# A change to a kernel

A Trainium2 kernel in raw Bass. Each change is traced through the code before it is run; then its result is given, and at the end why.

## The inputs

From the reference program:

~~~python
D_MODEL = 1024
BATCH = 1
SEQ = 1024
DEPTH = 1
HEAD_DIM = 64
SWA_Q_HEADS = 8
SWA_KV_HEADS = 2
SWA_GROUP = SWA_Q_HEADS // SWA_KV_HEADS
WINDOW = 128
SWA_BLOCK = 128
DIFF_HEADS = 4
DIFF_QBLOCK = 128
ROPE_THETA = 10000.0
N_EXPERTS = 32
TOP_K = 4
D_FF = D_MODEL
SWIGLU_LIMIT = 7.0
SWIGLU_ALPHA = 1.702
MOE_BLOCK = 128
RMS_EPS = 1e-5
SWA_Q_W = SWA_Q_HEADS * HEAD_DIM
SWA_KV_W = SWA_KV_HEADS * HEAD_DIM
DIFF_QK_W = DIFF_HEADS * 2 * HEAD_DIM
DIFF_V_W = DIFF_HEADS * 2 * HEAD_DIM
IN_SPLITS = (SWA_Q_W, SWA_KV_W, SWA_KV_W, DIFF_QK_W, DIFF_QK_W, DIFF_V_W, D_MODEL, D_MODEL)
IN_WIDTH = sum(IN_SPLITS)
kernel_name = "hybrid_swa_sink_diffattn_gated_moe"
_drawn_inputs = setup_inputs
def setup_inputs(seed: int = 0) -> dict:
    key = jax.random.key(seed)
    ks = jax.random.split(key, 22)
    n = lambda k, shape, s: jax.random.normal(k, shape, jnp.float32) * s
    L, D, E, F = DEPTH, D_MODEL, N_EXPERTS, D_FF
    return {
        "x": n(ks[0], (BATCH, SEQ, D), 1.0),
        "attn_norm_g": 1.0 + n(ks[1], (L, D), 0.01),
        "w_in": n(ks[2], (L, D, IN_WIDTH), D ** -0.5),
        "b_in": n(ks[3], (L, IN_WIDTH), 0.02),
        "swa_sinks": n(ks[4], (L, SWA_Q_HEADS), 0.5),
        "diff_lambda_q1": n(ks[5], (L, HEAD_DIM), 0.1),
        "diff_lambda_k1": n(ks[6], (L, HEAD_DIM), 0.1),
        "diff_lambda_q2": n(ks[7], (L, HEAD_DIM), 0.1),
        "diff_lambda_k2": n(ks[8], (L, HEAD_DIM), 0.1),
        "diff_subln_g": 1.0 + n(ks[9], (L, 2 * HEAD_DIM), 0.01),
        "w_swa_out": n(ks[10], (L, SWA_Q_W, D), SWA_Q_W ** -0.5),
        "w_diff_out": n(ks[11], (L, DIFF_V_W, D), DIFF_V_W ** -0.5),
        "w_o": n(ks[12], (L, D, D), D ** -0.5),
        "ffn_norm_g": 1.0 + n(ks[13], (L, D), 0.01),
        "router_w": n(ks[14], (L, D, E), D ** -0.5),
        "router_b": n(ks[15], (L, E), 0.01),
        "w1": n(ks[16], (L, E, D, 2 * F), D ** -0.5),
        "b1": n(ks[17], (L, E, 2 * F), 0.01),
        "w2": n(ks[18], (L, E, F, D), F ** -0.5),
        "b2": n(ks[19], (L, E, D), 0.01),
        "final_norm_g": 1.0 + n(ks[20], (D,), 0.01),
    }
def setup_inputs(seed=0):
    import zlib
    import numpy as np
    out = dict(_drawn_inputs(seed))
    spreads = {}
    factors = {'swa_sinks': 7.391,
     'diff_lambda_q1': 29.08,
     'diff_subln_g': 7.894,
     'b1': 8.0,
     'b2': 46.537,
     'final_norm_g': 200.0,
     'ffn_norm_g': 2.922,
     'router_b': 8.872}
    for name, (base, spread) in spreads.items():
        noise = np.random.default_rng([zlib.crc32(name.encode()), seed]).standard_normal(out[name].shape)
        drawn = base * np.exp(spread * noise) if base else spread * noise
        out[name] = __import__('jax').numpy.asarray(drawn.astype(out[name].dtype))
    for name, factor in factors.items():
        out[name] = (out[name] * factor).astype(out[name].dtype)
    return out
~~~

## The kernel

This version passes the check below. Parts that the changes do not touch are left out, as marked.

~~~python
import numpy as np
from contextlib import ExitStack
import concourse.bass as bass
from concourse import mybir
F32 = mybir.dt.float32
BF16 = mybir.dt.bfloat16
I32 = mybir.dt.int32
U32 = mybir.dt.uint32
ALU = mybir.AluOpType
ACT = mybir.ActivationFunctionType
AX = mybir.AxisListType
P = 128
D = 1024
S = 1024
NT = S // P
KD = D // P
HD = 64
SWA_HEADS, SWA_KV = 8, 2
DIFF_HEADS = 4
NEXP, TOPK = 32, 4
FF = 1024
EPS = 1e-5
ATT_SCALE = HD ** -0.5
LAM_INIT = 0.8 - 0.6
NEG = -1.0e30
C_QA, C_KA, C_VA, C_QB, C_KB, C_VB, C_GA, C_GB, C_END = 0, 512, 640, 768, 1280, 1792, 2304, 3328, 4352
NCAT = C_GA
CHUNKS = [(C_QA, 512), (C_KA, 256), (C_QB, 512), (C_KB, 512), (C_VB, 512)]
TURNED_CHUNKS = 4
UNITS = [(kind, i, j) for i in range(NT) for j in range(4) for kind in ("swa", "diff")]
NU = len(UNITS)
def shape_constants():
    q, k = np.arange(P)[:, None], np.arange(P)[None, :]
    ident = np.eye(P, dtype=np.float32)
    causal = np.where(k <= q, 0.0, NEG).astype(np.float32)
    before = np.where(k > q, 0.0, NEG).astype(np.float32)
    pos = np.arange(S, dtype=np.float32)
    inv = np.float32(10000.0) ** (-np.arange(0, HD, 2, dtype=np.float32) / np.float32(HD))
    ang = (pos[:, None] * inv[None, :].astype(np.float32)).astype(np.float32)
    c, s = np.cos(ang).astype(np.float32), np.sin(ang).astype(np.float32)
    cos = np.concatenate([c, c], 1).reshape(NT, P, HD).transpose(1, 0, 2).reshape(P, NT * HD)
    sin = np.concatenate([-s, s], 1).reshape(NT, P, HD).transpose(1, 0, 2).reshape(P, NT * HD)
    return np.ascontiguousarray(np.concatenate([ident, before, causal], 1)), np.ascontiguousarray(np.concatenate([cos, sin], 1))
def units_before(kind, u):
    return sum(1 for x in UNITS[:u] if x[0] == kind)
def keys_of(unit):
    kind, i, _ = unit
    if kind == "diff":
        return list(range(i + 1))
    return [i - 1, i] if i else [0]
def program(nc, a):
    with ExitStack() as kept:
        tabs_s = kept.enter_context(nc.sbuf_tensor("tabs_s", [P, 3 * P], F32))
        reg_h = kept.enter_context(nc.sbuf_tensor("reg_h", [P, 8192], F32))
        reg_r = kept.enter_context(nc.sbuf_tensor("reg_r", [P, 3 * 8192], F32))
        x_back = kept.enter_context(nc.semaphore("x_back"))
        attention_half(nc, a, tabs_s, reg_h, reg_r, x_back)
        expert_half(nc, a, tabs_s, reg_h, reg_r, x_back)
def attention_half(nc, a, tabs_s, reg_h, reg_r, x_back):
    tabs, rope = shape_constants()
    tabs_d = nc.inline_tensor(tabs, name="masks_table").ap()
    rope_d = nc.inline_tensor(rope, name="rope_table").ap()
    ctx = ExitStack()
    with ctx:
        def sb(name, shape, dt=F32):
            return ctx.enter_context(nc.sbuf_tensor(name, shape, dt))
        def sem(name):
            return ctx.enter_context(nc.semaphore(name))
        pair = [ctx.enter_context(nc.psum_tensor(f"pair{i}", [P, 1024], F32)) for i in range(2)]
        bank = [pair[i // 2][:, 512 * (i % 2):512 * (i % 2 + 1)] for i in range(4)]
        bank += [ctx.enter_context(nc.psum_tensor(f"bank{i}", [P, 512], F32))[:, :] for i in range(4, 8)]
        ident, causal, band = tabs_s[:, 0:P], tabs_s[:, 2 * P:3 * P], tabs_s[:, P:3 * P]
        small = sb("small", [P, 256])
        eps_c = small[:, 0:1]
        ss1, rms1, rstd1 = small[:, 8:16], small[:, 16:24], small[:, 24:32]
        lam_s, lam_e, neg_lam = small[:, 32:34], small[:, 34:36], small[:, 36:37]
        mx, nm, lsum, rinv = small[:, 40:44], small[:, 44:48], small[:, 48:52], small[:, 52:60]
        sink_e, coef = small[:, 60:64], small[:, 64:66]
        ssb, rmsb, rstdb = small[:, 72:104], small[:, 104:136], small[:, 136:168]
        sinks, neg_sinks = small[:, 168:176], small[:, 176:184]
        gate_bias = small[:, 184:200]
        lamv = sb("lamv", [P, 4 * HD])
        subln = sb("subln", [P, 2 * HD])
        early = sb("early", [P, D + NCAT + 2 * NT * HD])
        g1_b = early[:, 0:D]
        bias_b = early[:, D:D + NCAT]
        cos_s = early[:, D + NCAT:D + NCAT + NT * HD].rearrange("p (t d) -> p t d", t=NT)
        sin_s = early[:, D + NCAT + NT * HD:].rearrange("p (t d) -> p t d", t=NT)
        reg_qa = sb("reg_qa", [P, 4096])
        reg_qb = sb("reg_qb", [P, 4096])
        reg_ka = sb("reg_ka", [P, 2048])
        reg_p = reg_r[:, 0:8192]
        reg_w = reg_r[:, 8192:16384]
        reg_kv = reg_r[:, 16384:]
        reg_g = sb("reg_g", [P, 2048])
        hT = reg_h[:, :].rearrange("p (k n) -> p k n", k=KD)
        x2 = reg_h[:, :].rearrange("p (t n) -> p t n", t=NT)
        qaT = reg_qa[:, :].rearrange("p (j n) -> p j n", j=4)
        qbT = reg_qb[:, :].rearrange("p (j n) -> p j n", j=4)
        kaT = reg_ka[:, 0:1024]
        va = reg_ka[:, 1024:2048].rearrange("p (t e) -> p t e", t=NT)
        kbT = reg_kv[:, 0:4096].rearrange("p (j n) -> p j n", j=4)
        vb = reg_kv[:, 4096:8192].rearrange("p (t e) -> p t e", t=NT)
        wo_s = reg_kv.rearrange("p (k n) -> p k n", k=KD)
        wch = [reg_w[:, i * 4096:(i + 1) * 4096] for i in range(2)]
        oan = reg_w[:, 0:4096].rearrange("p (t j e) -> p t j e", t=NT, j=4)
        obn = reg_w[:, 4096:8192].rearrange("p (t j e) -> p t j e", t=NT, j=4)
        mixT = reg_w.rearrange("p (k n) -> p k n", k=KD)
        xin = [reg_p[:, i * 1024:(i + 1) * 1024] for i in range(2)]
        hn = [reg_p[:, 2048 + i * 1024:2048 + (i + 1) * 1024] for i in range(2)]
        junk = reg_p[:, 4096:5120]
        biased = [reg_p[:, 5120 + i * 512:5120 + (i + 1) * 512] for i in range(2)]
        roped = [reg_p[:, 6144 + i * 512:6144 + (i + 1) * 512] for i in range(2)]
        rot = [reg_p[:, 7168 + i * 512:7168 + (i + 1) * 512] for i in range(2)]
        probs = [[reg_p[:, (2 * b + c) * 1024:(2 * b + c + 1) * 1024] for c in range(2)] for b in range(2)]
        pT = [reg_p[:, 4096 + b * 1024:4096 + (b + 1) * 1024] for b in range(2)]
        junk_o = reg_p[:, 6144:6144 + P]
        w_sd = reg_p.rearrange("p (a j n) -> p a j n", a=2, j=4)
        ring = [reg_ka[:, 0:1024], reg_ka[:, 1024:2048], reg_g[:, 0:1024], reg_g[:, 1024:2048]]
        sg = [[early[:, (2 * b + c) * 512:(2 * b + c + 1) * 512] for c in range(2)] for b in range(2)]
        first_in, rope_in, late_in = sem("first_in"), sem("rope_in"), sem("late_in")
        x_in = [sem("x_in0"), sem("x_in1")]
        rms_ready = sem("rms_ready")
        h_ready = sem("h_ready")
        h_turned = sem("h_turned")
        hT_act, hT_dve = sem("hT_act"), sem("hT_dve")
        w_in_s = [sem("w_in0"), sem("w_in1")]
        proj_done, proj_taken = sem("proj_done"), sem("proj_taken")
        rope_ready, rope_turned, qk_stored = sem("rope_ready"), sem("rope_turned"), sem("qk_stored")
        lam_dot, lam_exp = sem("lam_dot"), sem("lam_exp")
        score_ready, max_ready, exp_ready = sem("score_ready"), sem("max_ready"), sem("exp_ready")
        mix_ready, p_turned = sem("mix_ready"), sem("p_turned")
        pT_act, pT_dve = sem("pT_act"), sem("pT_dve")
        pv_ready, o_taken = sem("pv_ready"), sem("o_taken")
        subln_rms, subln_done = sem("subln_rms"), sem("subln_done")
        o_turned, oaT_ready, obT_ready = sem("o_turned"), sem("oaT_ready"), sem("obT_ready")
        wsd_in, wo_in = sem("wsd_in"), sem("wo_in")
        gw_in = [sem(f"gw_in{i}") for i in range(4)]
        gate_ready, gate_sig, y_ready, mix_done = sem("gate_ready"), sem("gate_sig"), sem("y_ready"), sem("mix_done")
        x_d = a["x"][0].rearrange("(t p) n -> t p n", p=P)
        w_in_d = a["w_in"][0].rearrange("(k p) n -> p k n", p=P)
        N_FIRST, N_ROPE, N_LATE = 2 * 16, 2 * 16, 10 * 16
        NPROJ = len(CHUNKS) * NT
        block = ctx.enter_context(nc.Block())
        @block.sync
        def _(sp):
            sp.dma_start(xin[0], x_d[0]).then_inc(x_in[0], 16)
            sp.dma_start(g1_b, a["attn_norm_g"][0].partition_broadcast(P)).then_inc(first_in, 16)
            sp.dma_start(tabs_s[:, :], tabs_d).then_inc(first_in, 16)
            sp.dma_start(xin[1], x_d[1]).then_inc(x_in[1], 16)
            def load_chunk(c):
                at, n = CHUNKS[c]
                if c >= 2:
                    sp.wait_ge(proj_done, NT * (c - 1))
                sp.dma_start(wch[c % 2][:, 0:8 * n].rearrange("p (k n) -> p k n", k=KD),
                             w_in_d[:, :, at:at + n]).then_inc(w_in_s[c % 2], 16)
            load_chunk(0)
            sp.dma_start(early[:, D + NCAT:], rope_d).then_inc(rope_in, 16)
            sp.dma_start(bias_b, a["b_in"][0, 0:NCAT].partition_broadcast(P)).then_inc(rope_in, 16)
            for t in range(2, NT):
                sp.wait_ge(h_ready, t - 1)
                sp.dma_start(xin[t % 2], x_d[t]).then_inc(x_in[t % 2], 16)
            load_chunk(1)
            for n, name in enumerate(("diff_lambda_q1", "diff_lambda_k1", "diff_lambda_q2", "diff_lambda_k2")):
                sp.dma_start(lamv[:, n * HD:(n + 1) * HD], a[name][0].partition_broadcast(P)).then_inc(late_in, 16)
            sp.dma_start(subln[:, :], a["diff_subln_g"][0].partition_broadcast(P)).then_inc(late_in, 16)
            sp.dma_start(sinks, a["swa_sinks"][0].partition_broadcast(P)).then_inc(late_in, 16)
            with nc.allow_non_contiguous_dma(reason="2048 gate biases, one for a partition"):
                for n in range(4):
                    sp.dma_start(gate_bias[:, 4 * n:4 * n + 4],
                                 a["b_in"][0, C_GA + 512 * n:C_GA + 512 * (n + 1)].rearrange("(k p) -> p k", p=P)).then_inc(late_in, 16)
            for c in range(2, len(CHUNKS)):
                load_chunk(c)
            w_ga_gb = [a["w_in"][0, :, at:at + D].rearrange("(k p) n -> p k n", p=P) for at in (C_GA, C_GB)]
            sp.wait_ge(pv_ready, NU)
            def load_gate(g):
                if g >= 4:
                    d, br = (g - 4) // 2, g % 2
                    sp.wait_ge(gate_ready, 4 * d + 3 + br)
                d, br = g // 2, g % 2
                sp.dma_start(ring[g % 4].rearrange("p (k n) -> p k n", k=KD),
                             w_ga_gb[br][:, :, d * P:(d + 1) * P]).then_inc(gw_in[g % 4], 16)
            for g in range(2):
                load_gate(g)
            w_swa = a["w_swa_out"][0].rearrange("(g j d) n -> g d j n", g=2, j=4)
            sp.wait_ge(o_taken, NU)
            for g in range(2):
                sp.dma_start(w_sd[64 * g:64 * g + 64, 0, :, :], w_swa[g]).then_inc(wsd_in, 16)
            sp.dma_start(w_sd[:, 1, :, :], a["w_diff_out"][0].rearrange("(j p) n -> p j n", p=P)).then_inc(wsd_in, 16)
            for g in range(2, 4):
                load_gate(g)
            sp.dma_start(wo_s, a["w_o"][0].rearrange("(k p) n -> p k n", p=P)).then_inc(wo_in, 16)
            for g in range(4, 2 * KD):
                load_gate(g)
            sp.wait_ge(gate_ready, 4 * KD)
            sp.dma_start(x2, a["x"][0].rearrange("(t p) n -> p t n", p=P)).then_inc(x_back, 16)
        @block.scalar
        def _(act):
            def norm_rms(t):
                act.wait_ge(x_in[t % 2], 16 * (t // 2 + 1))
                act.activation(junk, xin[t % 2], ACT.Square, accum_out=ss1[:, t:t + 1])
                act.drain()
                act.activation(rms1[:, t:t + 1], ss1[:, t:t + 1], ACT.Sqrt, bias=eps_c, scale=1.0 / D).then_inc(rms_ready, 1)
            def store_h(t):
                act.wait_ge(h_turned, 2 * t + 1)
                act.activation(hT[:, 0:4, t * P:(t + 1) * P], bank[4 + 2 * (t % 2)][:, :].rearrange("p (k n) -> p k n", k=4),
                               ACT.Copy).then_inc(hT_act, 1)
            act.wait_ge(lam_dot, 1)
            def store_qk(n):
                c, t = divmod(n, NT)
                act.wait_ge(rope_turned, n + 1)
                b = bank[2 + n % 2]
                blk = slice(t * P, (t + 1) * P)
                if c == 1:
                    act.activation(kaT[:, blk], b[:, 0:P], ACT.Copy).then_inc(qk_stored, 1)
                else:
                    dst = {0: qaT, 2: qbT, 3: kbT}[c]
                    act.activation(dst[:, :, blk], b[:, :].rearrange("p (j n) -> p j n", j=4), ACT.Copy).then_inc(qk_stored, 1)
            for t in range(NT + 1):
                if t < NT:
                    norm_rms(t)
                if t >= 1:
                    store_h(t - 1)
                if t >= 3:
                    store_qk(t - 3)
            for n in range(NT - 2, TURNED_CHUNKS * NT):
                store_qk(n)
            act.wait_ge(lam_dot, 3)
            act.activation(lam_e, lam_s, ACT.Exp).then_inc(lam_exp, 1)
            def exps(u):
                kind, i, j = UNITS[u]
                n = len(keys_of(UNITS[u])) * P
                for c in range(2):
                    act.wait_ge(max_ready, 2 * u + c + 1)
                    if c == 0 and u >= 2:
                        act.wait_ge(p_turned, 2 * (u - 1))
                    s = 2 * (u % 2) + c
                    act.activation(probs[u % 2][c][:, 0:n], pair[c][:, 0:n], ACT.Exp, bias=nm[:, s:s + 1],
                                   scale=ATT_SCALE, accum_out=lsum[:, s:s + 1]).then_inc(exp_ready, 1)
                    if kind == "swa":
                        head = j + 4 * c
                        act.activation(sink_e[:, s:s + 1], sinks[:, head:head + 1], ACT.Exp, bias=nm[:, s:s + 1]).then_inc(exp_ready, 1)
            def store_p(u):
                kind = UNITS[u][0]
                n = len(keys_of(UNITS[u])) * P * (2 if kind == "swa" else 1)
                act.wait_ge(p_turned, 2 * u + 1)
                if u >= 2:
                    act.wait_ge(pv_ready, u - 1)
                w = min(n, 512)
                act.activation(pT[u % 2][:, 0:w], bank[4][:, 0:w], ACT.Copy).then_inc(pT_act, 1)
            act.wait_ge(late_in, N_LATE)
            for u in range(NU + 1):
                if u < NU:
                    exps(u)
                if u >= 1:
                    store_p(u - 1)
            act.wait_ge(o_taken, NU)
            act.activation(rmsb, ssb, ACT.Sqrt, bias=eps_c, scale=1.0 / (2 * HD)).then_inc(subln_rms, 1)
            for i in range(NT):
                act.wait_ge(o_turned, 2 * i + 1)
                act.activation(qaT[:, :, i * P:(i + 1) * P], bank[2 * (i % 2)][:, :].rearrange("p (j n) -> p j n", j=4),
                               ACT.Copy).then_inc(oaT_ready, 1)
            for s in range(4 * KD):
                d, br = s // 4, s % 2
                act.wait_ge(gate_ready, s + 1)
                if s >= 4:
                    act.wait_ge(mix_done, s // 2 - 1)
                act.activation(sg[(s // 2) % 2][br], bank[br][:, :], ACT.Sigmoid,
                               bias=gate_bias[:, 8 * br + d:8 * br + d + 1]).then_inc(gate_sig, 1)
        @block.vector
        def _(dve):
            dve.memset(eps_c, EPS).then_inc(lam_dot, 1)
            def norm(t):
                dve.wait_ge(rms_ready, t + 1)
                dve.reciprocal(rstd1[:, t:t + 1], rms1[:, t:t + 1])
                dve.drain()
                if t >= 2:
                    dve.wait_ge(h_turned, 2 * (t - 1))
                dve.scalar_tensor_tensor(out=hn[t % 2], in0=xin[t % 2], scalar=rstd1[:, t:t + 1], in1=g1_b,
                                         op0=ALU.mult, op1=ALU.mult).then_inc(h_ready, 1)
            def store_h(t):
                dve.wait_ge(h_turned, 2 * t + 2)
                dve.tensor_copy(hT[:, 4:8, t * P:(t + 1) * P],
                                bank[5 + 2 * (t % 2)][:, :].rearrange("p (k n) -> p k n", k=4)).then_inc(hT_dve, 1)
            def bias_and_rope(n):
                c, t = divmod(n, NT)
                at, w = CHUNKS[c]
                if n == 0:
                    dve.wait_ge(rope_in, N_ROPE)
                dve.wait_ge(proj_done, n + 1)
                b = bank[n % 2]
                if c == 4:
                    dve.tensor_tensor(vb[:, t, :], b[:, :], bias_b[:, at:at + w], ALU.add).then_inc(proj_taken, 1)
                    return
                w = P if c == 1 else 512
                if c == 1:
                    dve.tensor_tensor(va[:, t, :], b[:, P:2 * P], bias_b[:, at + P:at + 2 * P], ALU.add)
                x = biased[n % 2]
                dve.tensor_tensor(x[:, 0:w], b[:, 0:w], bias_b[:, at:at + w], ALU.add).then_inc(proj_taken, 1)
                dve.drain()
                heads = w // HD
                xv = x[:, 0:w].rearrange("p (h s e) -> p h s e", h=heads, s=2)
                r = rot[n % 2]
                rv = r[:, 0:w].rearrange("p (h s e) -> p h s e", h=heads, s=2)
                sv = sin_s[:, t, :].rearrange("p (s e) -> p s e", s=2)
                for h in range(2):
                    dve.tensor_tensor(rv[:, :, h, :], xv[:, :, 1 - h, :],
                                      sv[:, h, :].unsqueeze(1).to_broadcast([P, heads, HD // 2]), ALU.mult)
                dve.drain()
                dve.tensor_tensor(x[:, 0:w].rearrange("p (h e) -> p h e", h=heads), x[:, 0:w].rearrange("p (h e) -> p h e", h=heads),
                                  cos_s[:, t, :].unsqueeze(1).to_broadcast([P, heads, HD]), ALU.mult)
                dve.drain()
                if n >= 2:
                    dve.wait_ge(rope_turned, n - 1)
                o = roped[n % 2]
                if c == 0:
                    dve.tensor_tensor(o.rearrange("p (j g e) -> p g j e", j=4, g=2), x.rearrange("p (g j e) -> p g j e", g=2, j=4),
                                      r.rearrange("p (g j e) -> p g j e", g=2, j=4), ALU.add).then_inc(rope_ready, 1)
                else:
                    dve.tensor_tensor(o[:, 0:w], x[:, 0:w], r[:, 0:w], ALU.add).then_inc(rope_ready, 1)
            dve.wait_ge(first_in, N_FIRST)
            for t in range(NT + 1):
                if t < NT:
                    norm(t)
                if t >= 1:
                    store_h(t - 1)
                if t >= 2:
                    bias_and_rope(t - 2)
            for n in range(NT - 1, NPROJ):
                bias_and_rope(n)
            dve.wait_ge(late_in, N_LATE)
            for n in range(2):
                dve.tensor_tensor_reduce(junk_o[:, n * HD:(n + 1) * HD], lamv[:, 2 * n * HD:(2 * n + 1) * HD],
                                         lamv[:, (2 * n + 1) * HD:(2 * n + 2) * HD], 1.0, 0.0, ALU.mult, ALU.add,
                                         lam_s[:, n:n + 1]).then_inc(lam_dot, 1)
            dve.tensor_scalar(neg_sinks, sinks, -1.0, None, ALU.mult)
            dve.tensor_scalar(subln[:, :], subln[:, :], 1.0 - LAM_INIT, None, ALU.mult)
            dve.wait_ge(lam_exp, 1)
            dve.tensor_tensor(neg_lam, lam_e[:, 1:2], lam_e[:, 0:1], ALU.subtract)
            dve.drain()
            dve.tensor_scalar(neg_lam, neg_lam, -LAM_INIT, None, ALU.add)
            def maxima(u):
                kind, i, j = UNITS[u]
                keys = keys_of(UNITS[u])
                for c in range(2):
                    s = 2 * (u % 2) + c
                    dve.wait_ge(score_ready, 2 * u + c + 1)
                    n = len(keys) * P
                    masked = 2 * P if kind == "swa" and i else P
                    v = pair[c][:, n - masked:n]
                    dve.tensor_tensor_reduce(v, v, band if masked > P else causal, 1.0, NEG, ALU.add, ALU.max, mx[:, s:s + 1])
                    if n > masked:
                        dve.tensor_reduce(coef[:, c:c + 1], pair[c][:, 0:n - masked], AX.X, ALU.max)
                    dve.drain()
                    if kind == "swa":
                        head = j + 4 * c
                        dve.tensor_scalar(nm[:, s:s + 1], mx[:, s:s + 1], -ATT_SCALE, neg_sinks[:, head:head + 1],
                                          ALU.mult, ALU.min).then_inc(max_ready, 1)
                    elif n > masked:
                        dve.tensor_scalar(nm[:, s:s + 1], mx[:, s:s + 1], coef[:, c:c + 1], -ATT_SCALE, ALU.max, ALU.mult).then_inc(max_ready, 1)
                    else:
                        dve.tensor_scalar(nm[:, s:s + 1], mx[:, s:s + 1], -ATT_SCALE, None, ALU.mult).then_inc(max_ready, 1)
            def exp_count(u):
                return 2 * u + 2 * units_before("swa", u)
# ... lines 365 to 383 left out
            def store_p(u):
                kind, i, j = UNITS[u]
                n = len(keys_of(UNITS[u])) * P
                if kind == "swa" or n <= 512:
                    return
                dve.wait_ge(p_turned, 2 * u + 2)
                if u >= 2:
                    dve.wait_ge(pv_ready, u - 1)
                dve.tensor_copy(pT[u % 2][:, 512:n], bank[5][:, 0:n - 512]).then_inc(pT_dve, 1)
# ... lines 393 to 443 left out
            def turn_h(t):
                pe.wait_ge(h_ready, t + 1)
                for half in range(2):
                    if t >= 2:
                        pe.wait_ge(hT_act if half == 0 else hT_dve, t - 1)
                    for k in range(4):
                        ins = pe.transpose(bank[4 + 2 * (t % 2) + half][:, k * P:(k + 1) * P],
                                           hn[t % 2][:, (4 * half + k) * P:(4 * half + k + 1) * P], ident)
                    ins.then_inc(h_turned, 1)
# ... lines 453 to 466 left out
            def turn_rope(n):
                c, t = divmod(n, NT)
                if c >= TURNED_CHUNKS:
                    return
                pe.wait_ge(rope_ready, n + 1)
                if n >= 2:
                    pe.wait_ge(qk_stored, n - 1)
                for j in range(1 if c == 1 else 4):
                    ins = pe.transpose(bank[2 + n % 2][:, j * P:(j + 1) * P], roped[n % 2][:, j * P:(j + 1) * P], ident)
                ins.then_inc(rope_turned, 1)
# ... lines 477 to 590 left out
CAP = 384
CT = CAP // P
VARIANTS = [96] + list(range(128, CAP + 1, 16))
EXTRA = NEXP + (S * TOPK) // (CAP + 1)
NLIST = 48
CANDS = 2 * NEXP
ROWS = S + CAP
PIECES = 4
PC = FF // PIECES
SWIGLU_LIMIT, SWIGLU_ALPHA = 7.0, 1.702
# ... lines 601 to 619 left out
def expert_half(nc, a, tabs_s, reg_h, reg_r, x_back):
# ... lines 621 to 624 left out
    xn_d = nc.dram_tensor("xn_rows", [ROWS, D], F32, kind="Internal").ap()
    acc_d = nc.dram_tensor("acc_rows", [ROWS, D], F32, kind="Internal").ap()
    with ExitStack() as ctx:
        def sb(name, shape, dt=F32):
            return ctx.enter_context(nc.sbuf_tensor(name, shape, dt))
        def sem(name):
            return ctx.enter_context(nc.semaphore(name))
        bank = [ctx.enter_context(nc.psum_tensor(f"xbank{i}", [P, 512], F32)) for i in range(8)]
# ... lines 633 to 723 left out
        def by_slots(eng, count, body):
            def choose(vs):
                if len(vs) == 1:
                    body(vs[0])
                    return
                half = (len(vs) + 1) // 2
                with eng.If(count <= vs[half - 1]):
                    choose(vs[:half])
                with eng.Else():
                    choose(vs[half:])
            choose(VARIANTS)
        def by_tiles(eng, count, body):
            with eng.If(count <= P):
                body(1)
            with eng.Else():
                with eng.If(count <= 2 * P):
                    body(2)
                with eng.Else():
                    body(3)
        def item(eng, what, i):
            return eng.value_load(listi[0:1, what, bass.ds(i, 1)], min_val=0, max_val=(NEXP - 1, CAP)[what])
        def items(eng):
            eng.wait_ge(list_ready, 1)
            return eng.value_load(nitem[0:1, 0:1], min_val=NEXP, max_val=EXTRA)
# ... lines 748 to 752 left out
        def _(sp):
            sp.dma_start(fcs[:, :], fc_d).then_inc(route_in, 16)
            sp.dma_start(g2_b, a["ffn_norm_g"][0].partition_broadcast(P)).then_inc(route_in, 16)
            sp.dma_start(rw, a["router_w"][0].rearrange("(k p) e -> p k e", p=P)).then_inc(route_in, 16)
            sp.dma_start(rb_b, a["router_b"][0].partition_broadcast(P)).then_inc(route_in, 16)
            sp.dma_start(b1n, a["b1"][0]).then_inc(route_in, 16)
            sp.dma_start(b2n, a["b2"][0]).then_inc(route_in, 16)
# ... lines 760 to 763 left out
            def first_piece(q):
                for half in range(2):
                    sp.dma_start(w1r[:, q, :, half, :], w1_d[0, q, :, :, half, :]).then_inc(w1_in[q], 16)
# ... lines 767 to 791 left out
            sp.wait_ge(rows_added, n_items * (16 * CT) + 16)
            sp.dma_start(fin_g, a["final_norm_g"].partition_broadcast(P)).then_inc(f_g, 16)
            for t in range(NT):
                sp.dma_start(fin[t], acc_d[t * P:(t + 1) * P, :]).then_inc(f_in[t], 16)
# ... lines 796 to 802 left out
            def take_waits(before):
                pool.wait_ge(waits_taken, before)
                pool.tensor_tensor(spare[:, 8:9], fcs[0:1, 0:1], fcs[0:1, 1:2], ALU.add).then_inc(waits_taken, 1)
            pool.memset(spare[:, 8:9], 0.0).then_inc(waits_taken, 1)
            def gather(i_next, n):
                def rows(tiles):
                    pool.wait_ge(slots_ready, i_next + 1)
                    if not (isinstance(i_next, int) and i_next == 0):
                        pool.wait_ge(x_turned, CT * 2 * i_next)
                        take_waits(2 * i_next - 2 if isinstance(i_next, bass.RuntimeValue) else 1)
                    for m in range(tiles):
                        pool.indirect_dma_start(out=xg[:, m, :], out_offset=None, in_=xn_d,
                                                in_offset=bass.IndirectOffsetOnAxis(ap=idxg[:, m:m + 1].bitcast(U32), axis=0)).then_inc(rows_in, 16)
                    for m in range(tiles, CT):
                        pool.dma_start(spare[:, m:m + 1], fcs[0:1, m:m + 1]).then_inc(rows_in, 16)
                by_tiles(pool, n, rows)
            def scatter(i, n):
                def rows(tiles):
                    pool.wait_ge(sslots_ready, i + 1)
                    pool.wait_ge(yrow_act, CT * (i + 1) + 1)
                    pool.wait_ge(yrow_dve, CT * (i + 1) + 1)
                    take_waits(2 * i + 3)
                    for m in range(tiles):
                        pool.indirect_dma_start(out=acc_d, out_offset=bass.IndirectOffsetOnAxis(ap=idxs[:, m:m + 1].bitcast(U32), axis=0),
                                                in_=yrow[:, m, :], in_offset=None, compute_op=ALU.add).then_inc(rows_added, 16)
                    for m in range(tiles, CT):
                        pool.dma_start(spare[:, 4 + m:5 + m], fcs[0:1, m:m + 1]).then_inc(rows_added, 16)
                by_tiles(pool, n, rows)
# ... lines 831 to 846 left out
            def norm_rms(t):
                act.wait_ge(x2_done, 2 * (t + 1))
                act.activation(junk, x2[:, t, :], ACT.Square, accum_out=ss2[:, t:t + 1])
                act.drain()
                act.activation(rms2[:, t:t + 1], ss2[:, t:t + 1], ACT.Sqrt, bias=eps_c, scale=1.0 / D).then_inc(rms2_ready, 1)
            def store_xn(t):
                act.wait_ge(xn_turned, 2 * t + 1)
                if t >= 2:
                    act.wait_ge(logits_done, t - 1)
                act.activation(xnT[t % 2][:, 0:4, :], bank[4 + 2 * (t % 2)][:, :].rearrange("p (k n) -> p k n", k=4), ACT.Copy).then_inc(xnT_act, 1)
# ... lines 857 to 870 left out
            def turn_x(i_next, n):
                def tiles(nt):
                    for m in range(nt):
                        act.wait_ge(x_turned, i_next * 2 * CT + (2 * m + 1))
                        act.activation(xT[:, 0:4, m * P:(m + 1) * P], bank[(6, 0, 6)[m]][:, :].rearrange("p (k n) -> p k n", k=4), ACT.Copy).then_inc(xT_act, 1 + (CT - nt) * (m == nt - 1))
                by_tiles(act, n, tiles)
            def sigmoids(i, n):
                def body(nv):
                    for f in range(KD):
                        act.wait_ge(gate_ready, i * KD + (f + 1))
                        act.activation(sg[f % 2][:, 0:nv], gl[f % 2][:, 0:nv], ACT.Sigmoid, scale=SWIGLU_ALPHA).then_inc(sig_ready, 1)
                by_slots(act, n, body)
            def store_y(i, n):
                def body(nv):
                    if nv <= P:
                        act.sem_inc(down_taken, KD)
                        return
                    for d in range(KD):
                        act.wait_ge(down_done, i * KD + (d + 1))
                        act.activation(yT[:, d, 0:nv], bank[4 + d % 2][:, 0:nv], ACT.Copy).then_inc(down_taken, 1)
                by_slots(act, n, body)
            def weigh_y(i, n):
                def tiles(nt):
                    act.wait_ge(sslots_ready, i + 1)
                    if nt == 1:
                        act.wait_ge(down_done, i * KD + KD // 2)
                        act.activation(yrow[:, 0, 0:512], bank[4][:, :], ACT.Copy, scale=gates_s[:, 0:1]).then_inc(yrow_act, CT)
                        return
                    for m in range(nt):
                        act.wait_ge(y_turned, i * 2 * CT + (2 * m + 1))
                        act.activation(yrow[:, m, 0:512], bank[(6, 4, 6)[m]][:, :], ACT.Copy, scale=gates_s[:, m:m + 1]).then_inc(yrow_act, 1 + (CT - nt) * (m == nt - 1))
                by_tiles(act, n, tiles)
# ... lines 903 to 921 left out
            def residual(t):
                if t == 0:
                    dve.wait_ge(x_back, 16)
                for half in range(2):
                    v = x2[:, t, half * 512:(half + 1) * 512]
                    dve.wait_ge(o_proj, 2 * t + half + 1)
                    dve.tensor_tensor(v, v, bank[2 + half][:, :], ALU.add).then_inc(x2_done, 1)
            def norm(t):
                if t == 0:
                    dve.wait_ge(route_in, 6 * 16)
                    dve.wait_ge(order_in, 16)
                dve.wait_ge(rms2_ready, t + 1)
                dve.reciprocal(rstd2[:, t:t + 1], rms2[:, t:t + 1])
                dve.drain()
                if t >= 2:
                    dve.wait_ge(xn_turned, 2 * (t - 1))
                    dve.wait_ge(xn_out[t % 2], 16 * (t // 2))
                dve.scalar_tensor_tensor(out=xn[t % 2], in0=x2[:, t, :], scalar=rstd2[:, t:t + 1], in1=g2_b,
                                         op0=ALU.mult, op1=ALU.mult).then_inc(xn_ready, 1)
            def store_xn(t):
                dve.wait_ge(xn_turned, 2 * t + 2)
                if t >= 2:
                    dve.wait_ge(logits_done, t - 1)
                dve.tensor_copy(xnT[t % 2][:, 4:8, :], bank[5 + 2 * (t % 2)][:, :].rearrange("p (k n) -> p k n", k=4)).then_inc(xnT_dve, 1)
            def best(t):
                dve.wait_ge(logits_done, t + 1)
                dve.tensor_tensor(lg[:, t, :], bank[t % 2][:, 0:NEXP], rb_b, ALU.add).then_inc(logits_taken, 1)
                dve.drain()
                dve.max(top[:, t, :], lg[:, t, :])
                dve.drain()
                dve.max_index(topi[:, t, :], top[:, t, :], lg[:, t, :])
                dve.tensor_scalar(ntop[:, t:t + 1], top[:, t, 0:1], -1.0, None, ALU.mult)
                dve.drain()
                dve.tensor_copy(topf[:, t, :], topi[:, t, 0:TOPK]).then_inc(top_ready, 1)
# ... lines 956 to 985 left out
            def add_b2(ns):
                for n in ns:
                    t, half = n // 2, n % 2
                    dve.wait_ge(b2_done, n + 1)
                    v = x2[:, t, half * 512:(half + 1) * 512]
                    dve.tensor_tensor(v, v, bank[6 + n % 2][:, :], ALU.add).then_inc(acc_ready, 1)
# ... lines 992 to 1031 left out
            def slots(i_next):
                e = item(dve, 0, i_next)
                dve.tensor_copy(rk0, rankm[:, bass.ds(e, 1), :].rearrange("p o t -> p (o t)"))
                dve.tensor_copy(basec, lists[:, 2, bass.ds(i_next, 1)])
                dve.tensor_copy(gcur[:, :, 3:6], gparts[:, bass.ds(e, 1), :, :].rearrange("p o t v -> p (o t) v"))
                dve.drain()
                dve.tensor_scalar(rk, rk0, basec, None, ALU.subtract)
                dve.drain()
                for t in range(NT):
                    ins = dve.tensor_scalar(onehot[:, t, :], iota_s, rk[:, t:t + 1], None, ALU.is_equal)
                ins.then_inc(hot_ready, 1)
# ... lines 1043 to 1059 left out
            def turn_x(i_next, n):
                def tiles(nt):
                    for m in range(nt):
                        dve.wait_ge(x_turned, i_next * 2 * CT + (2 * m + 2))
                        dve.tensor_copy(xT[:, 4:8, m * P:(m + 1) * P], bank[(7, 1, 7)[m]][:, :].rearrange("p (k n) -> p k n", k=4)).then_inc(xT_dve, 1 + (CT - nt) * (m == nt - 1))
                by_tiles(dve, n, tiles)
# ... lines 1066 to 1081 left out
            def weigh_y(i, n):
                def tiles(nt):
                    if nt == 1:
                        dve.wait_ge(down_done, (i + 1) * KD)
                        dve.tensor_scalar(yrow[:, 0, 512:1024], bank[5][:, :], gates_s[:, 0:1], None, ALU.mult).then_inc(yrow_dve, CT)
                        return
                    for m in range(nt):
                        dve.wait_ge(y_turned, i * 2 * CT + (2 * m + 2))
                        dve.tensor_scalar(yrow[:, m, 512:1024], bank[(7, 5, 7)[m]][:, :], gates_s[:, m:m + 1], None, ALU.mult).then_inc(yrow_dve, 1 + (CT - nt) * (m == nt - 1))
                by_tiles(dve, n, tiles)
            def bias(j):
                e = item(dve, 0, j)
                dve.tensor_copy(b1c, b1T[:, bass.ds(e, 1), :].rearrange("p o f -> p (o f)"))
                dve.drain()
            def pass_on():
                dve.tensor_copy(idxa, idxg)
                dve.tensor_copy(gatea, gateg)
                dve.drain()
            def keep_slots(i):
                dve.wait_ge(rows_added, 16 * CT * i + 16)
                dve.tensor_copy(idxs, idxa)
                dve.tensor_copy(gates_s, gatea).then_inc(sslots_ready, 1)
                dve.drain()
# ... lines 1105 to 1142 left out
            def turn_xn(t):
                pe.wait_ge(xn_ready, t + 1)
                for half in range(2):
                    if t >= 2:
                        pe.wait_ge(xnT_act if half == 0 else xnT_dve, t - 1)
                    for k in range(4):
                        ins = pe.transpose(bank[4 + 2 * (t % 2) + half][:, k * P:(k + 1) * P],
                                           xn[t % 2][:, (4 * half + k) * P:(4 * half + k + 1) * P], ident)
                    ins.then_inc(xn_turned, 1)
            def logits(t):
                if t == 0:
                    pe.wait_ge(route_in, 6 * 16)
                    pe.wait_ge(order_in, 16)
                pe.wait_ge(xnT_act, t + 1)
                pe.wait_ge(xnT_dve, t + 1)
                if t >= 2:
                    pe.wait_ge(logits_taken, t - 1)
                for k in range(KD):
                    ins = pe.matmul(bank[t % 2][:, 0:NEXP], xnT[t % 2][:, k, :], rw[:, k, :], start=(k == 0), stop=(k == KD - 1))
                ins.then_inc(logits_done, 1)
            def out_product(t):
                for half in range(2):
                    if t:
                        pe.wait_ge(x2_done, 2 * t - 1 + half)
                    for k in range(KD):
                        ins = pe.matmul(bank[2 + half][:, :], mixT[:, k, t * P:(t + 1) * P], wo_s[:, k, half * 512:(half + 1) * 512],
                                        start=(k == 0), stop=(k == KD - 1))
                    ins.then_inc(o_proj, 1)
# ... lines 1171 to 1193 left out
            def b2_product(ns):
                for n in ns:
                    t, half = n // 2, n % 2
                    if n >= 2:
                        pe.wait_ge(acc_ready, n - 1)
                    pe.matmul(bank[6 + n % 2][:, :], gT[:, t * P:(t + 1) * P], b2n[:, half * 512:(half + 1) * 512],
                              start=True, stop=True).then_inc(b2_done, 1)
# ... lines 1201 to 1211 left out
            def slots(i_next):
                pe.wait_ge(hot_ready, i_next + 1)
                for m in range(CT):
                    for t in range(NT):
                        ins = pe.matmul(bank[5][:, m * 6:(m + 1) * 6], onehot[:, t, m * P:(m + 1) * P], gcur[:, t, :],
                                        start=(t == 0), stop=(t == NT - 1))
                ins.then_inc(slots_done, 1)
            def turn_x(i_next, n):
                pe.wait_ge(rows_in, (i_next + 1) * 16 * CT)
                def tiles(nt):
                    for m in range(nt):
                        if m == 1 and not isinstance(i_next, int):
                            pe.wait_ge(up_taken, i_next * KD - 1)
                        if m == 2:
                            pe.wait_ge(xT_act, i_next * CT + 1)
                            pe.wait_ge(xT_dve, i_next * CT + 1)
                        for k in range(KD):
                            ins = pe.transpose(bank[(6, 0, 6)[m] + k // 4][:, (k % 4) * P:(k % 4 + 1) * P], xg[:, m, k * P:(k + 1) * P], ident)
                            if k % 4 == 3:
                                ins.then_inc(x_turned, 1 + 2 * (CT - nt) * (m == nt - 1 and k == KD - 1))
# ... lines 1232 to 1235 left out
                def body(nv):
                    for f in range(KD):
                        q, c = divmod(f * P, PC)
                        if c == 0:
                            pe.wait_ge(w1_in[q], (i + 1) * 32)
                        b = 2 * (f % 2)
                        if f >= 2:
                            pe.wait_ge(up_taken, i * KD + (f - 1))
                        for h in range(2):
                            for k in range(KD):
                                ins = pe.matmul(bank[b + h][:, 0:nv], w1r[:, q, k, h, c:c + P], xT[:, k, 0:nv], start=(k == 0), stop=(k == KD - 1))
                        ins.then_inc(up_done, 1)
# ... lines 1248 to 1317 left out
_INS = ["x", "attn_norm_g", "w_in", "b_in", "swa_sinks", "diff_lambda_q1", "diff_lambda_k1", "diff_lambda_q2", "diff_lambda_k2",
        "diff_subln_g", "w_swa_out", "w_diff_out", "w_o", "ffn_norm_g", "router_w", "router_b", "w1", "b1", "w2", "b2", "final_norm_g"]
def kernel(**inputs):
# ... lines 1321 to 1324 left out
    for name in _INS:
        v = np.ascontiguousarray(inputs[name])
        arrays[f"in_{name}"] = v
        args[name] = nc.dram_tensor(f"in_{name}", v.shape, mybir.dt.from_np(v.dtype), kind="ExternalInput").ap()
    args["out"] = nc.dram_tensor("out_rows", (1, S, D), F32, kind="ExternalOutput").ap()
# ... lines 1330 to 1333 left out
~~~

## The check

Each version is built for the chip and then run in the instruction-level simulator with its race detector on. The run must end, and the outputs must be finite and agree with the reference within bounds. A version can fail by a data race, a semaphore race, a deadlock, NaN or inf, wrong values, a read of memory that it has not written, or a refusal by the build. The simulator fills memory that was never written with NaN and refuses most reads of bytes that still belong to an earlier tile.

## Change 1, to the kernel above

~~~diff
--- before.py
+++ after.py
@@ -155,11 +155,12 @@
                 sp.dma_start(wch[c % 2][:, 0:8 * n].rearrange("p (k n) -> p k n", k=KD),
                              w_in_d[:, :, at:at + n]).then_inc(w_in_s[c % 2], 16)
             load_chunk(0)
-            sp.dma_start(early[:, D + NCAT:], rope_d).then_inc(rope_in, 16)
-            sp.dma_start(bias_b, a["b_in"][0, 0:NCAT].partition_broadcast(P)).then_inc(rope_in, 16)
             for t in range(2, NT):
                 sp.wait_ge(h_ready, t - 1)
                 sp.dma_start(xin[t % 2], x_d[t]).then_inc(x_in[t % 2], 16)
+                if t == 3:
+                    sp.dma_start(early[:, D + NCAT:], rope_d).then_inc(rope_in, 16)
+                sp.dma_start(bias_b, a["b_in"][0, 0:NCAT].partition_broadcast(P)).then_inc(rope_in, 16)
             load_chunk(1)
             for n, name in enumerate(("diff_lambda_q1", "diff_lambda_k1", "diff_lambda_q2", "diff_lambda_k2")):
                 sp.dma_start(lamv[:, n * HD:(n + 1) * HD], a[name][0].partition_broadcast(P)).then_inc(late_in, 16)
~~~

### Trace

1. The diff has one hunk in the SP block of `attention_half`.
   - The removed pair loaded `early[:, D + NCAT:]` (cos/sin) and `bias_b`, each once, each adding 16 to `rope_in`, before the x loop.
   - The new rope load sits under `if t == 3:`.
   - The new `bias_b` load is at loop level, outside that `if`, so it is issued for every t in `range(2, NT)`.
   - Buffers touched: both parts of `early`. Semaphore touched: `rope_in`. `N_ROPE` is unchanged.

2. Counts. With NT = 8 the loop runs t = 2..7. That gives six bias loads and one rope load, so `rope_in` ends at 7 * 16 = 112. `N_ROPE` is 2 * 16 = 32, and its only printed wait is `dve.wait_ge(rope_in, N_ROPE)` at n == 0.

3. SP run by hand.
   - t=2: `sp.wait_ge(h_ready, 1)`, xin[0] load, bias load A.
   - t=3: wait h_ready >= 2, xin[1] load, rope load R, bias load B.
   - t=4: wait h_ready >= 3, xin[0] load, bias load C.
   - t=5 and t=6 do the same with h_ready 4 and 5.
   - t=7: wait h_ready >= 6, xin[1] load, bias load F.

4. Can this deadlock? DVE trips 0, 1 and 2 run norm(0), norm(1) and norm(2), raising h_ready to 3, before `bias_and_rope(0)` waits on `rope_in`. norm(2) needs the xin[0] reload, which SP issues after h_ready >= 1. Loads A, R and B need only h_ready >= 2, reached in trip 1. `rope_in` therefore reaches 32 without DVE passing its wait. store_h(0) and store_h(1) depend on PE turns of h and not on `rope_in`. No cycle appears.

5. Are A and B ordered? Both write all 128 partitions of `bias_b`, which is `early[:, D:D + NCAT]`, 2304 fp32 columns. Between their issues SP waits only for `h_ready` 2, which DVE gives after norm(1). norm(1) depends on `x_in[1]`, `first_in` and `rms_ready`, and none of these follows A's completion. No instruction waits on `rope_in` before B is issued. The Trainium skill, in "DMA: Bandwidth & Descriptors", states that two DMAs on the same queue or engine are not ordered in their writes, and that only the full completion semaphore is an ordering. A and B are two unordered writes to the same bytes.

6. Does equal content close step 5? Both carry the same `b_in` values, so the final numbers would match. The accesses remain unordered all the same, and the race detector concerns accesses.

7. DVE reads against the later loads. `bias_and_rope(0)` reads `bias_b[:, at:at + w]` with at=0, w=512, once `rope_in` is at least 32. Load C is issued once h_ready is 3, which norm(2) has given just before that read. SP never waits for `proj_taken` before C, D, E or F. The t=7 load F is issued after h_ready 6, when DVE trips 2 to 4 have run or are running bias_and_rope(0..2), reading `bias_b`. Write against read is unordered, a second data race on the same bytes.

8. Does the 32 on `rope_in` identify its increments? A + B, A + R or B + C can supply it, and partial engine increments can mix as well. The wait can thus pass with R not landed, and `sv = sin_s[:, t, :]` could then read unwritten columns. This is a semaphore race, and possibly a read of unwritten memory. It is met at DVE's wait after norm(2), while B can be issued already after norm(1).

9. Remaining places. The xin reloads keep their `h_ready` waits. `load_chunk(1)` now queues behind extra traffic but keeps its own `w_in_s[1]`. The `sg` buffers reuse the start of `early` much later, where `sg[1][1]` ends at column 2048 and overlaps `bias_b` from column 1024. The shapes of both loads are unchanged, so nothing new is illegal for the build, and no space grows.

10. Weighing. The overlapping `bias_b` writes A and B are unordered on every schedule and come first in issue order. The writes against DVE's reads follow. The ambiguous `rope_in >= 32` wait ranks close behind as a semaphore race, and unwritten rope columns depend on timing. The forecast is a data race on `bias_b`, with a semaphore race as the main alternative.

Verdict before the run: it fails with a data race (chance of passing: 3 in 100).

### Result

The version failed with a data race.

~~~text
RaceCondition: Single-core race (core 0)
WRITE(early) without proper synchronization with prior op WRITE(early) that updates rope_in to 16, but this WRITE only waited on rope_in >= 0. Both are SDMA packets (numbered per (queue, engine) ring, over the whole run, in the order their producers registered them): prior is packets on HWDGE queue of SP (qSPDynamicHW) engines 0,1,2,3,4,5,6,7,8,9,10,11,12,13,14,15 (#6 on engine 0); current is packets on HWDGE queue of SP (qSPDynamicHW) engines 0,1,2,3,4,5,6,7,8,9,10,11,12,13,14,15 (#9 on engine 0): same ring (engine 0), but no packet from #6 up to (not including) #9 carries DMB or WB, and a bi [cut]
Prior Instruction I-59 :  SP DMACopy out=[dt.float32@early_set+1024:[[4352, 128], [1, 2304]]] in=[dt.float32@in_b_in_set:[[0, 128], [1, 2304]]] queue=qSPDynamicHW mode=Copy oob_is_err=True cce_op=AluOpType.bypass single_packet=False ant_dge_precooked=True  update:S[rope_in]+=16
Current Instruction I-63 :  SP DMACopy out=[dt.float32@early_set+1024:[[4352, 128], [1, 2304]]] in=[dt.float32@in_b_in_set:[[0, 128], [1, 2304]]] queue=qSPDynamicHW mode=Copy oob_is_err=True cce_op=AluOpType.bypass single_packet=False ant_dge_precooked=True  update:S[rope_in]+=16
~~~

## Trying a fix

Step 5 found this fault: I-59 is its load A and I-63 its load B, both writing columns 1024 to 3327 of `early`, and B "only waited on rope_in >= 0". The unguarded `bias_b` line must be issued once, so that two increments make 32.

~~~diff
--- before.py
+++ after.py
@@ -161,5 +161,5 @@
                 if t == 3:
                     sp.dma_start(early[:, D + NCAT:], rope_d).then_inc(rope_in, 16)
-                sp.dma_start(bias_b, a["b_in"][0, 0:NCAT].partition_broadcast(P)).then_inc(rope_in, 16)
+                    sp.dma_start(bias_b, a["b_in"][0, 0:NCAT].partition_broadcast(P)).then_inc(rope_in, 16)
             load_chunk(1)
             for n, name in enumerate(("diff_lambda_q1", "diff_lambda_k1", "diff_lambda_q2", "diff_lambda_k2")):
~~~

Under `if t == 3:` each table is loaded once, into disjoint columns, and `rope_in` ends at exactly 32, so the DVE wait covers both loads before its first read. The new risk is a deadlock from the later issue, but it needs only `h_ready` 2, and DVE gives 3 before waiting on `rope_in`. No later bias load remains to meet a read. A pass is likely. Chance of passing: 96 in 100.

The patched version passed the check.

The pass confirms that one `bias_b` load, placed with the rope load at t == 3, neither races nor deadlocks in the simulator; the patched version was not run on a chip. The patch cures the fault and adds no wait. It gives up the repeated bias loads and keeps the later issue of both tables. No other place to mend shows in the printed lines.

## Why change 1 failed

The rule is in the Trainium skill's page "DMA: Bandwidth & Descriptors": the same queue or engine does not order two DMAs' writes, but a completion semaphore does. Before the change `bias_b` was written once, and the total of `rope_in` equalled `N_ROPE`.

The reported pair writes the same values, so it alone would leave the right bytes on a chip. The same line can still harm a chip: of the surplus increments, those from faster engines can fill DVE's count before the rope load has landed on a slow engine. The page warns of this for DMAs sharing a semaphore. This effect was not run.

The trace in hindsight. The forecast of a data race on `bias_b` was right, and step 5 decided it.

Four steps contain false words. Step 5 says "No instruction waits on `rope_in` before B is issued", but DVE may already be blocked there if SP is slow. What holds is that SP itself never waits on it. Step 9 says `sg[1][1]` "overlaps `bias_b` from column 1024", but `sg[1][1]` covers 1536 to 2048 and it is `sg[1][0]` that starts at 1024. Step 8 says "A + B, A + R or B + C can supply it", but an engine's semaphore increment lands only after every earlier write from that engine, so B's full count implies those of A and R. What holds is that A + R can supply it, and that increments of several loads from fast engines can mix to 32 while a slow engine is behind. Step 7 says that at load F the DVE trips 2 to 4 "have run or are running" and calls write against read unordered, but `h_ready` reaches 6 only with norm(5) in trip 5, so the reads of bias_and_rope(0..2) are over before F is issued. F is unordered against the reads of bias_and_rope(3) to bias_and_rope(7), and the step's pair of load C and the read in bias_and_rope(0) holds.

The result settles step 6: equal contents do not excuse the pair. It leaves open steps 7 and 8. The patched version has neither the repeated loads of step 7 nor the surplus increments of step 8. Its run also ended, which agrees with step 4 that the later issue makes no cycle.

To carry over. When a DMA is moved into a loop, count how often it is issued against its semaphore's wait total, and check that a wait, on the issuing engine or through another engine, orders the earlier load's completion before the same bytes are written again. Check the indentation of each moved line separately.
